# A change to a kernel

A Trainium2 kernel in Tile. Each change is traced through the code before it is run; then its result is given, and at the end why.

## The inputs

From the reference program:

~~~python
D_MODEL = 1024
BATCH = 1
SEQ = 256
DEPTH = 2
SGU_CHUNK = 128
SGU_GROUPS = 4
SGU_WIDTH = 512
SGU_GROUP_W = SGU_WIDTH // SGU_GROUPS
SSM_WIDTH = 512
SSM_GROUP = 16
SSM_GROUPS = SSM_WIDTH // SSM_GROUP
SSM_STATE = 64
DT_MIN = 0.001
DT_MAX = 0.1
ATT_HEADS = 8
HEAD_DIM = 64
ATT_WIDTH = ATT_HEADS * HEAD_DIM
MOBA_BLOCK = 256
MOBA_TOPK = 3
Q_CHUNK = 128
N_BRANCH = 3
IN_COLS = 2 * SGU_WIDTH + SSM_WIDTH + 3 * ATT_WIDTH + N_BRANCH * D_MODEL
D_FF = -(-8 * D_MODEL // (3 * 256)) * 256
DN_ALPHA = (2 * DEPTH) ** 0.25
DN_BETA = (8 * DEPTH) ** -0.25
LN_EPS = 1e-5
NEG_INF = -1e30
kernel_name = "gated_hybrid_gmlp_s5_moba_deepnorm"
~~~

The reference program's inputs, by name, type and shape:

~~~text
x: float32 [1, 256, 1024]
w_in: float32 [2, 1024, 6144]
sgu_ln_g: float32 [2, 512]
sgu_ln_b: float32 [2, 512]
sgu_w: float32 [2, 4, 128, 128]
sgu_b: float32 [2, 4, 128]
ssm_lambda_re: float32 [2, 32, 64]
ssm_lambda_im: float32 [2, 32, 64]
ssm_log_dt: float32 [2, 32]
ssm_b_re: float32 [2, 32, 64, 16]
ssm_b_im: float32 [2, 32, 64, 16]
ssm_c_re: float32 [2, 32, 16, 64]
ssm_c_im: float32 [2, 32, 16, 64]
ssm_d: float32 [2, 512]
glu_w: float32 [2, 512, 512]
glu_b: float32 [2, 512]
w_branch_a: float32 [2, 512, 1024]
w_branch_b: float32 [2, 512, 1024]
w_branch_c: float32 [2, 512, 1024]
w_out: float32 [2, 1024, 1024]
ln1_g: float32 [2, 1024]
ln1_b: float32 [2, 1024]
ffn_w1: float32 [2, 1024, 2816]
ffn_w3: float32 [2, 1024, 2816]
ffn_w2: float32 [2, 2816, 1024]
ln2_g: float32 [2, 1024]
ln2_b: float32 [2, 1024]
~~~

## The kernel

This version passes the check below. Parts that the changes do not touch are left out, as marked.

~~~python
import math
from collections import deque
from contextlib import ExitStack
import concourse.bass as bass
import concourse.tile as tile
from concourse import mybir
from concourse._compat import with_exitstack
from concourse.masks import make_identity
F32 = mybir.dt.float32
F32R = mybir.dt.float32r
I32 = mybir.dt.int32
AF = mybir.ActivationFunctionType
OP = mybir.AluOpType
AX = mybir.AxisListType
P = 128
D = 1024
S = 256
DEPTH = 2
KD = D // P
FFT = 22
ALPHA = (2 * DEPTH) ** 0.25
EPS = 1e-5
GC = 0.044715
GS = math.sqrt(2.0 / math.pi)
# ... lines 25 to 40 stand in the diff
    plan += [("in_as", 3072 + D + 512 * c, q) for c in range(2) for q in range(4)]
    plan += [("glu", m, 0) for m in range(2)]
# ... lines 43 to 59 stand in the diff
class Weights:
    def __init__(self, nc, pool, wts):
        self.nc, self.pool, self.wts = nc, pool, wts
        self.n = DEPTH * NPC
        self.raw, self.split = {}, {}
        self.nr = self.ns = self.at = 0
    def _raw(self, upto):
        while self.nr < min(upto, self.n):
            t = self.pool.tile([P, 1024], F32, tag="raw", name=f"raw{self.nr}", bufs=RAW)
            self.nc.sync.dma_start(t, self.wts[self.nr])
            self.raw[self.nr] = t
            self.nr += 1
    def _split(self, upto):
        nc = self.nc
        while self.ns < min(upto, self.n):
            i = self.ns
            self._raw(i + 1)
            t = self.raw.pop(i)
# ... lines 78 to 84 stand in the diff
            self._raw(i + 1 + LOOK_RAW)
    def get(self, what):
        assert PLAN[self.at % NPC][0] == what, (PLAN[self.at % NPC], what)
        self._split(self.at + 1 + LOOK_SP)
        r = self.split.pop(self.at)
        self.at += 1
        return r
@with_exitstack
def tile_hybrid_trunk(ctx: ExitStack, tc: tile.TileContext, x, xt, wts, prm, sbc, sgw, sgb, lng, sgl, out):
    nc = tc.nc
    V, A, G, T_ = nc.vector, nc.scalar, nc.gpsimd, nc.tensor
# ... lines 96 to 109 stand in the diff
    prs = cp.tile([P, 56 * DEPTH], F32, name="prs")
    nc.sync.dma_start(prs, prm)
    xtmp = [wp.tile([P, 1024], F32, tag="raw", name=f"xt{i}", bufs=RAW) for i in range(2)]
    for t in range(2):
        nc.sync.dma_start(xtmp[t], xt[t])
    W._raw(2)
    ident = cp.tile([P, P], F32, name="ident")
    make_identity(nc, ident)
    dist = cp.tile([P, 384], F32, name="dist")
    G.iota(dist[:, 0:128], pattern=[[-1, 128]], base=0, channel_multiplier=1, allow_small_or_imprecise_dtypes=True)
    G.iota(dist[:, 128:384], pattern=[[-1, 256]], base=128, channel_multiplier=1, allow_small_or_imprecise_dtypes=True)
    G.affine_select(dist[:, 0:128], dist[:, 0:128], pattern=[[-1, 128]], compare_op=OP.is_ge, fill=BIG,
                    base=0, channel_multiplier=1)
    G.affine_select(dist[:, 128:384], dist[:, 128:384], pattern=[[-1, 256]], compare_op=OP.is_ge, fill=BIG,
                    base=128, channel_multiplier=1)
    mhalf = cp.tile([P, 1], F32, name="mhalf")
    G.memset(mhalf, -0.5)
    def split_x(src, t, k0):
        hi = xT[:, 0, k0:k0 + 4, t * P:(t + 1) * P]
        A.activation(hi, src, AF.Copy)
        V.tensor_tensor(xT[:, 1, k0:k0 + 4, t * P:(t + 1) * P], src, hi.bitcast(F32), OP.subtract)
# ... lines 131 to 133 left out
    W._split(2)
    for t in range(2):
        nc.sync.dma_start(xres[t], x[t])
    NS = DEPTH * 16
    par = {n: cp.tile([P, NS], F32, name="par_" + n) for n in ("r", "c", "s", "cr", "ci")}
    d_half = cp.tile([P, 4 * DEPTH], F32, name="d_half")
    gb_half = cp.tile([P, 4 * DEPTH], F32, name="gb_half")
    def ssm_params():
# ... lines 142 to 144 left out
        scr = work("gq", name="scr", bufs=3)
# ... lines 146 to 152 left out
        ta, tb, tcc, td, te, dt, th, em, two, sn = (free.pop() for _ in range(10))
        ti = free.pop().bitcast(I32)
        magic = 12582912.0
        def horner(o, z, cs):
            ts(o, z, cs[0], OP.mult)
            for c in cs[1:]:
                stt(o, o, c, z, OP.add, OP.mult)
        def exp_parts(z):
            ts(ta, z, 89.0, OP.min, -104.0, OP.max)
            ts(tb, ta, 1.0 / math.log(2.0), OP.mult, magic, OP.add)
            ts(tb, tb, magic, OP.subtract)
            stt(ta, tb, -0.693359375, ta, OP.mult, OP.add)
            stt(ta, tb, 2.12194440e-4, ta, OP.mult, OP.add)
            horner(em, ta, [1.0 / math.factorial(k) for k in range(8, 0, -1)])
            ts(tb, tb, 128.0, OP.min, -127.0, OP.max)
            ts(ti, tb, 127.0, OP.add, 8388608.0, OP.mult)
            return ti.bitcast(F32)
        two = exp_parts(ldt)
        stt(dt, em, 1.0, two, OP.add, OP.mult)
# ... lines 172 to 174 left out
        stt(par["r"], em, 1.0, two, OP.add, OP.mult)
        tt(em, em, two, OP.mult)
        stt(em, two, 1.0, em, OP.subtract, OP.add)
        ts(ta, th, 0.5, OP.mult)
        ts(tb, ta, 1.0 / math.pi, OP.mult, magic, OP.add)
        ts(tb, tb, magic, OP.subtract)
        for c in (3.140625, 9.67502593994140625e-4, 1.509957990978376432e-7):
            stt(ta, tb, -c, ta, OP.mult, OP.add)
# ... lines 183 to 185 left out
        stt(sn, sn, 1.0, ta, OP.add, OP.mult)
        horner(td, tb, [(-1) ** k / f(2 * k) for k in range(8, 0, -1)])
        stt(td, td, 1.0, sn, OP.add, OP.mult)
        ts(par["s"], td, 2.0, OP.mult)
        stt(sn, sn, -2.0, sn, OP.mult, OP.mult)
        ts(par["c"], sn, 1.0, OP.add)
        tt(em, em, par["c"], OP.mult)
        tt(em, em, sn, OP.add)
# ... lines 194 to 196 left out
        tt(ta, ta, tb, OP.add)
        V.reciprocal(te, ta)
        tt(ta, em, lre, OP.mult)
        tt(tb, td, lim, OP.mult)
        tt(ta, ta, tb, OP.add)
        tt(par["cr"], ta, te, OP.mult)
        tt(ta, td, lre, OP.mult)
        tt(tb, em, lim, OP.mult)
        tt(ta, ta, tb, OP.subtract)
        tt(par["ci"], ta, te, OP.mult)
    ssm_params()
    cpad = cp.tile([P, 2, 16, 32], F32, name="cpad")
    G.memset(cpad, 0.0)
    def mm(o, l, r, start, stop):
        T_.matmul(o, l, r, start=start, stop=stop, skip_group_check=True)
    def mm3(o, wh, wl, ah, al, start, stop, w_moves):
        prods = ((wh, ah), (wh, al), (wl, ah))
# ... lines 214 to 225 stand in the diff
            h, l = pcs[q]
            for kk in range(2):
                k = 2 * q + kk
                mm3(outs[t], h[:, 512 * kk:512 * kk + 512], l[:, 512 * kk:512 * kk + 512],
                    lhs(0, k, t), lhs(1, k, t), k == 0, k == ktiles - 1, True)
        if order == "kt":
            for q in range(npc):
# ... lines 233 to 244 stand in the diff
        return xT[:, part, k, t * P:(t + 1) * P]
    def w_stationary(what, o):
        h, l = W.get(what)
        for k in range(KD):
            mm3(o, h[:, P * k:P * k + P], l[:, P * k:P * k + P], xT[:, 0, k, :], xT[:, 1, k, :],
                k == 0, k == KD - 1, False)
        tick()
    def gelu2(o, src, half=False):
        shp = list(src.shape)
        sqv = work("gq", name="gq", bufs=3)[:, :math.prod(shp[1:])]
        if len(shp) == 3:
            sqv = sqv.rearrange("p (a b) -> p a b", a=shp[1])
        A.activation(sqv, src, AF.Square, scale=math.sqrt(GC * (4 if half else 1)))
# ... lines 258 to 280 stand in the diff
            V.scalar_tensor_tensor(y[:, c], y[:, c], rs, gb[1][:, c], OP.mult, OP.add)
            if last:
# ... lines 283 to 289 stand in the diff
    def bcast(dst, src, n):
        nc.sync.dma_start(dst, bass.AP(tensor=src.tensor, offset=src.offset, ap=[[0, P], [1, n]]))
    def br_tiles(name):
        return [sp.tile([P, 4, S], F32R, tag="br" + s, name=name + s, bufs=2) for s in "hl"]
    def ssm_prep(l):
        bst = work("tg", name="bst", bufs=4).rearrange("p (c i h) -> p c i h", c=2, i=16)
        nc.sync.dma_start(bst.rearrange("p c i h -> p (c i h)"), sbc[l, 0])
        cst = work("tg", name="cst", bufs=4).rearrange("p (c i h) -> p c i h", c=2, i=16)
        nc.sync.dma_start(cst.rearrange("p c i h -> p (c i h)"), sbc[l, 1])
        bb = sp.tile([P, 2, 16, 32], F32, tag="kT", name="bb")
        G.memset(bb, 0.0)
        bq = work("gq", (P, 2, 16, 16), name="bq", bufs=3)
        lc = slice(16 * l, 16 * l + 16)
        bc = {n: par[n][:, lc].unsqueeze(2).to_broadcast([P, 16, 16]) for n in ("cr", "ci")}
        for c in range(2):
            G.tensor_tensor(bq[:, 0], bst[:, 0], bc["cr" if c == 0 else "ci"], OP.mult)
            G.tensor_tensor(bq[:, 1], bst[:, 1], bc["ci" if c == 0 else "cr"], OP.mult)
            for q in range(2):
                pr = slice(64 * q, 64 * q + 64)
                G.tensor_tensor(bb[pr, c, :, 16 * q:16 * q + 16], bq[pr, 0], bq[pr, 1],
                                OP.subtract if c == 0 else OP.add)
        tab = sp.tile([P, 16, 2, P], F32, tag="tab", name="tab")
# ... lines 312 to 314 left out
        while m < P:
            w = min(16, 256 // m)
            for i in range(0, 16, w):
                ii = slice(i, i + w)
                cm = tab[:, ii, 0:1, m - 1:m].to_broadcast([P, w, 2, m])
                sm = tab[:, ii, 1:2, m - 1:m].to_broadcast([P, w, 2, m])
                n = tab[:, ii, :, m:2 * m]
                u = sp.tile([P, 512], F32, tag="tabt", name="tabt", bufs=1)[:, :w * 2 * m]
                u = u.rearrange("p (i c t) -> p i c t", i=w, c=2)
                E = V if l == 0 and (i // w) % 2 == 0 else G
                E.tensor_tensor(u, tab[:, ii, :, 0:m], sm, OP.mult)
                E.tensor_tensor(n, tab[:, ii, :, 0:m], cm, OP.mult)
                E.tensor_tensor(n[:, :, 0], n[:, :, 0], u[:, :, 1], OP.subtract)
                E.tensor_tensor(n[:, :, 1], n[:, :, 1], u[:, :, 0], OP.add)
            m *= 2
        for c in range(2):
            for q in range(2):
                G.tensor_scalar(cpad[64 * q:64 * q + 64, c, :, 16 * q:16 * q + 16], cst[64 * q:64 * q + 64, c],
                                0.5 if c == 0 else -0.5, None, OP.mult)
# ... lines 334 to 340 stand in the diff
                V.tensor_tensor(bt[1][:, c], b, bt[0][:, c].bitcast(F32), OP.subtract)
# ... lines 342 to 347 stand in the diff
        sg_b = work("tg", name="sg_b", bufs=4)
        bcast(sg_g, sgl[l, 0], 512)
        bcast(sg_b, sgl[l, 1], 512)
        wtr = sp.tile([P, 4, P], F32, tag="wtr", name="wtr")
        nc.sync.dma_start(wtr, sgw[l])
        G.affine_select(wtr, wtr, pattern=[[0, 4], [1, P]], compare_op=OP.is_ge, fill=0.0,
# ... lines 354 to 380 stand in the diff
            cs = [tab[:, i, c, :].unsqueeze(1).unsqueeze(1).to_broadcast([P, 2, 2, P]) for c in range(2)]
            a1 = work("sa", (P, 2, 2, P))
            a2 = work("sb", (P, 2, 2, P))
            v = work("sv", (P, 2, 2, P))
            b = b.rearrange("p c (h s) -> p c h s", h=2)
            V.tensor_tensor(a1, b, cs[0], OP.mult)
            V.tensor_tensor(a2, b, cs[1], OP.mult)
            G.tensor_tensor(v[:, 0], a1[:, 0], a2[:, 1], OP.add)
            G.tensor_tensor(v[:, 1], a1[:, 1], a2[:, 0], OP.subtract)
            ss[i] = (cs, v)
        def ssm_scan(i):
            cs, v = ss[i]
            g = work("sg", (P, 2, 2, P), bufs=1)
            rb = par["r"][:, 16 * l + i:16 * l + i + 1].to_broadcast([P, P])
            for c in range(2):
                V.tensor_tensor_scan(g[:, c, 0], rb, v[:, c, 0], 0.0, OP.mult, OP.add)
            ini = sp.tile([P, 2, 2], F32, tag="ini", name="ini", bufs=2)
            e = g[:, :, 0, P - 1]
            V.tensor_scalar(ini[:, 0], e, tab[:, i, 1, P - 1:P], None, OP.mult)
            V.scalar_tensor_tensor(ini[:, 1, 0:1], e[:, 0:1], tab[:, i, 0, P - 1:P], ini[:, 0, 1:2], OP.mult, OP.subtract)
            V.scalar_tensor_tensor(ini[:, 1, 1:2], e[:, 1:2], tab[:, i, 0, P - 1:P], ini[:, 0, 0:1], OP.mult, OP.add)
            for c in range(2):
                V.tensor_tensor_scan(g[:, c, 1], rb, v[:, c, 1], ini[:, 1, c:c + 1], OP.mult, OP.add)
            a1 = work("sa", (P, 2, 2, P))
            a2 = work("sb", (P, 2, 2, P))
            h = work("sv", (P, 2, 2, P))
            V.tensor_tensor(a1, g, cs[0], OP.mult)
            V.tensor_tensor(a2, g, cs[1], OP.mult)
            G.tensor_tensor(h[:, 0], a1[:, 0], a2[:, 1], OP.subtract)
            G.tensor_tensor(h[:, 1], a1[:, 1], a2[:, 0], OP.add)
            ss[i] = h
        ys = {}
        def ssm_y(i):
# ... lines 414 to 420 stand in the diff
                          tile_position=(0, 32 * r))
            if r == 3:
                xh = work("gx", (P, S), bufs=1)
                dd = d_half[:, 4 * l + j:4 * l + j + 1]
# ... lines 425 to 446 stand in the diff
        brc = br_tiles("brc")
        at, atp = {}, {}
# ... lines 449 to 455 stand in the diff
            V.scalar_tensor_tensor(sc, dist, -(2.0 ** -(h + 1)), b[:, 0:384], OP.mult, OP.add)
            st = sp.tile([P, 3, 2], F32, tag="ast", name="ast", bufs=2)
            seg = [sc[:, 0:128], sc[:, 128:384]]
            for i in range(2):
                V.tensor_reduce(st[:, 0, i:i + 1], seg[i], AX.X, OP.max, negate=True)
            for i in range(2):
                A.activation(seg[i], seg[i], AF.Exp, bias=st[:, 0, i:i + 1], accum_out=st[:, 1, i:i + 1])
            V.reciprocal(st[:, 2], st[:, 1])
            for i in range(2):
                G.tensor_scalar(seg[i], seg[i], st[:, 2, i:i + 1], None, OP.mult)
            at[h] = sc
# ... lines 467 to 479 stand in the diff
            T_.matmul(po[:, 0:256], vt[0][:, hc], pt[:, 0:256], start=True, stop=False, skip_group_check=True,
                      tile_position=tp)
            T_.matmul(po[:, 128:256], vt[1][:, hc], pt[:, 256:384], start=False, stop=True, skip_group_check=True,
                      tile_position=tp)
# ... lines 484 to 538 stand in the diff
                A.activation(g, pg[t], AF.Tanh, scale=0.5)
                tg.append(g)
            return tg
        def merge(t, c, tg, ps, first):
            cc = slice(512 * c, 512 * c + 512)
            if first:
                V.scalar_tensor_tensor(merged[t][:, cc], tg, 1.0, ps, OP.add, OP.mult)
            else:
                V.scalar_tensor_tensor(tg, tg, 1.0, ps, OP.add, OP.mult)
# ... lines 548 to 571 stand in the diff
                    mm3(b[:, m, :], h_[:, c0:c0 + P], l_[:, c0:c0 + P], zt[0][:, k, :], zt[1][:, k, :],
                        k == 0, k == 3, False)
            t = work("gq", (P, 2, S), name="gl", bufs=3)
            for m in range(2):
                mi = 2 * m2 + m
                A.activation(t[:, m], b[:, m], AF.Tanh, scale=0.5, bias=gb_half[:, 4 * l + mi:4 * l + mi + 1])
            mc = slice(2 * m2, 2 * m2 + 2)
# ... lines 579 to 621 stand in the diff
        for i in range(2):
            bcast(gb2[i], lng[l, 1, i], D)
        def swi(o, p1, p3):
            t = work("sa", name="swt")
            V_in = t.rearrange("p (a b) -> p a b", a=p1.shape[1]) if len(p1.shape) == 3 else t
            A.activation(V_in, p1, AF.Tanh, scale=0.5)
            V.scalar_tensor_tensor(V_in, V_in, 1.0, p1, OP.add, OP.mult)
            V.tensor_tensor(o, V_in, p3, OP.mult)
        hT = {}
# ... lines 631 to 639 stand in the diff
            hh = work("sb", name="hh")
# ... lines 641 to 668 stand in the diff
            if i % 2 == 0:
                hc = br_tiles("hc")
            hh = work("sb", (P, 2, S), name="hh2")
            swi(hh, pp[0], pp[1])
            s = slice(2 * (i % 2), 2 * (i % 2) + 2)
            A.activation(hc[0][:, s, :], hh, AF.Copy, scale=0.5)
# ... lines 675 to 695 stand in the diff
    a = {k: np.asarray(v) for k, v in inp.items()}
    f = np.float32
    r = {}
    x = a["x"][0]
    r["x"] = np.ascontiguousarray(x.reshape(2, P, D))
    r["xt"] = np.ascontiguousarray(x.reshape(2, P, KD, P).transpose(0, 3, 2, 1).reshape(2, P, D))
    wts = np.empty((DEPTH * NPC, P, 1024), f)
    n = 0
    def act_st(w, c, q):
        return w[256 * q:256 * q + 256, c:c + 512].reshape(2, P, 512).transpose(1, 0, 2).reshape(P, 1024)
    def w_st(w, c):
        return w[:, c:c + P].reshape(-1, P, P).transpose(1, 0, 2).reshape(P, -1)
    for l in range(DEPTH):
        for what, c, q in PLAN:
            if what == "in_as":
                v = act_st(a["w_in"][l], c, q)
            elif what == "in_ws":
                v = w_st(a["w_in"][l], c)
            elif what in ("bra", "brb", "brc"):
                v = act_st(a["w_branch_" + what[2]][l], c, q)
            elif what == "glu":
                v = np.concatenate([w_st(a["glu_w"][l], P * (2 * c + m)) for m in range(2)], 1)
            elif what == "out":
                v = act_st(a["w_out"][l], c, q)
            elif what in ("w1as", "w3as"):
                v = act_st(a["ffn_" + what[:2]][l], c, q)
            elif what in ("w1", "w3"):
                v = w_st(a["ffn_" + what][l], P * c)
# ... lines 724 to 728 left out
    def states(z):
        return z.reshape(DEPTH, 16, P).transpose(2, 0, 1).reshape(P, DEPTH * 16)
    def chans(z):
        return z.reshape(DEPTH, 4, P).transpose(2, 0, 1).reshape(P, DEPTH * 4)
# ... lines 733 to 735 left out
    b = np.stack([a["ssm_b_re"], a["ssm_b_im"]], 1).reshape(DEPTH, 2, 16, P, 16).transpose(0, 3, 1, 2, 4)
    c = np.stack([a["ssm_c_re"], a["ssm_c_im"]], 1).reshape(DEPTH, 2, 16, 2, 16, 64)
    c = c.transpose(0, 3, 5, 1, 2, 4).reshape(DEPTH, P, 2, 16, 16)
    r["sbc"] = np.ascontiguousarray(np.stack([b, c], 1).reshape(DEPTH, 2, P, 512))
    r["sgw"] = np.ascontiguousarray(a["sgu_w"].transpose(0, 3, 1, 2))
    r["sgb"] = np.ascontiguousarray(a["sgu_b"].reshape(DEPTH, 512))
# ... lines 742 to 745 left out
def kernel(**inputs):
# ... lines 747 to 753 left out
    for name in _ARGS:
        v = data[name]
        arrays[f"in_{name}_dram"] = v
        args.append(nc.dram_tensor(f"in_{name}_dram", v.shape, _mybir.dt.from_np(v.dtype), kind="ExternalInput").ap())
    args.append(nc.dram_tensor("out_0_dram", (S, D), _mybir.dt.float32, kind="ExternalOutput").ap())
# ... lines 759 to 761 left out
    return r.results[0]["out_0_dram"].reshape(1, S, D)
~~~

## The check

Each version is built for the chip and then run in the instruction-level simulator with its race detector on. The run must end, and the outputs must be finite and agree with the reference within bounds. A version can fail by a data race, a semaphore race, a deadlock, NaN or inf, wrong values, a read of memory that it has not written, or a refusal by the build. The simulator fills memory that was never written with NaN and refuses most reads of bytes that still belong to an earlier tile. Tile gives a tile its slot at its first write; tiles of one tag take their slots in the order in which the code first writes them, while other ready work may be reordered; a deadlock over slots is found when the kernel is built.

## Change 1, to the kernel above

~~~diff
--- before.py
+++ after.py
@@ -25,16 +25,23 @@
 BIG = 2.56e32
 RAW, NSP = 4, 6
 LOOK_RAW, LOOK_SP = 4, 2
-POOL_LO = 0
+SSM_AT, SSM_STEP = 8, 2.7
+ATT_AT, ATT_STEP, ATT_LAG = 24, 1.7, 1.5
+ON_POOL = (2, 3, 72, 73)
+MANUAL = True
+W2_STEP = (3, 2, 2, 2, 2, 2, 2, 2, 1)
+def on_pool(i):
+    i %= NPC
+    return i in ON_POOL or 8 <= i < 56 and i % 3 == 2
 def piece_plan():
     plan = []
     plan += [("in_as", 2560, q) for q in range(4)]
     plan += [("in_ws", 1024 + P * m, 0) for m in range(4)]
+    plan += [("in_as", 512, q) for q in range(4)]
+    plan += [("in_ws", P * m, 0) for m in range(4)]
     plan += [("in_ws", 2048 + P * m, 0) for m in range(4)]
     plan += [("in_ws", 1536 + P * m, 0) for m in range(4)]
-    plan += [("in_as", 512, q) for q in range(4)]
-    plan += [("in_ws", P * m, 0) for m in range(4)]
-    for b in (2, 0):
+    for b in (0, 2):
         for c in range(2):
             plan += [("in_as", 3072 + b * D + 512 * c, q) for q in range(4)]
             plan += [("br" + "abc"[b], 512 * c, q) for q in range(2)]
@@ -43,17 +50,13 @@
     plan += [("brb", 512 * c, q) for c in range(2) for q in range(2)]
     plan += [("out", 512 * c, q) for c in range(2) for q in range(4)]
     plan += [("w1as", 0, q) for q in range(4)] + [("w3as", 0, q) for q in range(4)]
-    w2next = 0
+    done = 0
     for i in range(9):
         m = 4 + 2 * i
         plan += [("w1", m, 0), ("w1", m + 1, 0), ("w3", m, 0), ("w3", m + 1, 0)]
-        if i == 0:
-            plan += [("w2", kk, 0) for kk in range(4)]
-            w2next = 4
-        else:
-            plan += [("w2", kk, 0) for kk in range(w2next, w2next + 2)]
-            w2next += 2
-    plan += [("w2", kk, 0) for kk in range(w2next, FFT)]
+        plan += [("w2", kk, 0) for kk in range(done, done + W2_STEP[i])]
+        done += W2_STEP[i]
+    plan += [("w2", kk, 0) for kk in range(done, FFT)]
     return plan
 PLAN = piece_plan()
 NPC = len(PLAN)
@@ -78,7 +81,7 @@
             hi = self.pool.tile([P, 1024], F32R, tag="whi", name=f"whi{i}", bufs=NSP)
             lo = self.pool.tile([P, 1024], F32R, tag="wlo", name=f"wlo{i}", bufs=NSP)
             nc.scalar.activation(hi, t, AF.Copy)
-            eng = nc.gpsimd if POOL_LO and i % POOL_LO == POOL_LO - 1 else nc.vector
+            eng = nc.gpsimd if on_pool(i) else nc.vector
             eng.tensor_tensor(lo, t, hi.bitcast(F32), OP.subtract)
             self.split[i] = (hi, lo)
             self.ns += 1
@@ -96,14 +99,18 @@
     cp = ctx.enter_context(tc.tile_pool(name="cp", bufs=1))
     wp = ctx.enter_context(tc.tile_pool(name="wp", bufs=1))
     sp = ctx.enter_context(tc.tile_pool(name="sp", bufs=1))
-    ps_acc = ctx.enter_context(tc.tile_pool(name="psacc", bufs=4, space=bass.MemoryType.PSUM))
-    ps_mm = ctx.enter_context(tc.tile_pool(name="psmm", bufs=4, space=bass.MemoryType.PSUM))
+    psum = ctx.enter_context(tc.tile_pool(name="pp", bufs=1, space=bass.MemoryType.PSUM))
     def work(tag, shape=(P, 512), name=None, bufs=2):
         return sp.tile(list(shape), F32, tag=tag, name=name or tag, bufs=bufs)
-    def acc(name):
-        return ps_acc.tile([P, 512], F32, tag="acc", name=name)
-    def mmb(name):
-        return ps_mm.tile([P, 512], F32, tag="mm", name=name)
+    if MANUAL:
+        ctx.enter_context(tc.manual_schedule())
+    turn = {}
+    def bank(group, name):
+        n = turn.get(group, 0)
+        turn[group] = n + 1
+        return psum.tile([P, 512], F32, tag=f"b{group[n % len(group)]}", name=name)
+    AS, WS, SD, PY, ACC = (0, 1, 2), (3, 4), (5, 6), (7,), (0, 1, 2, 7)
+    FF, XT, PV = (3, 4, 5, 6), (5, 6), (4,)
     W = Weights(nc, wp, wts)
     xT = cp.tile([P, 2, KD, S], F32R, name="xT")
     xres = [cp.tile([P, D], F32, name=f"xres{t}") for t in range(2)]
@@ -214,12 +221,15 @@
         for n, (w, a) in enumerate(prods):
             l, r = (a, w) if w_moves else (w, a)
             mm(o, l, r, start and n == 0, stop and n == 2)
-    side = deque()
-    def tick(n=1):
-        for _ in range(n):
-            if side:
-                side.popleft()()
-    def act_stationary(what, lhs, ktiles, outs, order="kt", ticks=1):
+    side = []
+    def at_piece(n, f):
+        side.append((n, len(side), f))
+        side.sort(key=lambda e: e[:2])
+    def tick():
+        n = W.at % NPC or NPC
+        while side and side[0][0] <= n:
+            side.pop(0)[2]()
+    def act_stationary(what, lhs, ktiles, outs, order="kt", mid=None):
         npc = ktiles // 2
         pcs = []
         def go(q, t):
@@ -233,12 +243,14 @@
                 pcs.append(W.get(what))
                 go(q, 0)
                 go(q, 1)
-                tick(ticks)
+                tick()
         else:
             for q in range(npc):
                 pcs.append(W.get(what))
                 go(q, 0)
-                tick(ticks)
+                tick()
+            if mid:
+                mid()
             for q in range(npc):
                 go(q, 1)
     def x_lhs(part, k, t):
@@ -258,23 +270,24 @@
         V.scalar_tensor_tensor(sqv, sqv, 1.0, src, OP.add, OP.mult)
         A.activation(sqv, sqv, AF.Tanh, scale=GS * (2 if half else 1))
         V.scalar_tensor_tensor(o, sqv, 1.0, src, OP.add, OP.mult)
-    def rstd_of(y, n, eps, name):
-        st = sp.tile([P, 2, 6], F32, tag="bst", name="bst", bufs=2)
-        for i in range(n // 512):
-            V.bn_stats(st[:, i, :], y[:, 512 * i:512 * i + 512])
+    def rstd_of(st, eps):
         mv = sp.tile([P, 2], F32, tag="mv", name="mv", bufs=2)
-        V.bn_aggr(mv, st[:, :n // 512, :])
+        V.bn_aggr(mv, st)
         ve = sp.tile([P, 1], F32, tag="ve", name="ve", bufs=2)
         G.tensor_scalar(ve, mv[:, 1:2], eps, None, OP.add)
         rs = sp.tile([P, 1], F32, tag="rs", name="rs", bufs=2)
         G.tensor_tensor(rs, ve, mhalf, OP.pow)
         return mv[:, 0:1], rs
-    def layer_norm(t, pss, gb, last):
+    lns = {}
+    def ln_half(t, h, ps):
+        c = slice(512 * h, 512 * h + 512)
+        if h == 0:
+            lns[t] = sp.tile([P, 2, 6], F32, tag="bst", name="bst", bufs=2)
+        V.scalar_tensor_tensor(xres[t][:, c], xres[t][:, c], ALPHA, ps, OP.mult, OP.add)
+        V.bn_stats(lns[t][:, h, :], xres[t][:, c])
+    def ln_fin(t, gb, last):
         y = xres[t]
-        for h in range(2):
-            c = slice(512 * h, 512 * h + 512)
-            V.scalar_tensor_tensor(y[:, c], y[:, c], ALPHA, pss[h], OP.mult, OP.add)
-        mu, rs = rstd_of(y, D, EPS, "ln")
+        mu, rs = rstd_of(lns.pop(t), EPS)
         for h in range(2):
             c = slice(512 * h, 512 * h + 512)
             V.scalar_tensor_tensor(y[:, c], y[:, c], mu, gb[0][:, c], OP.subtract, OP.mult)
@@ -283,7 +296,7 @@
                 nc.sync.dma_start(out[t * P:(t + 1) * P, c], y[:, c])
     def x_transpose(t):
         for h in range(2):
-            b = mmb("xtp").rearrange("p (k s) -> p k s", k=4)
+            b = bank(XT, "xtp").rearrange("p (k s) -> p k s", k=4)
             for k in range(4):
                 T_.transpose(b[:, k, :], xres[t][:, 512 * h + P * k:512 * h + P * k + P], ident)
             split_x(b, t, 4 * h)
@@ -334,7 +347,7 @@
         def b_transpose():
             bt = [cp.tile([P, 2, 4, P], F32R, tag="bt" + s, name="bt" + s) for s in "hl"]
             for c in range(2):
-                b = mmb("btp").rearrange("p (j s) -> p j s", j=4)
+                b = bank(WS, "btp").rearrange("p (j s) -> p j s", j=4)
                 for j in range(4):
                     T_.transpose(b[:, j, :], bb[:, c, 4 * j:4 * j + 4, :].rearrange("p i h -> p (i h)"), ident)
                 A.activation(bt[0][:, c], b, AF.Copy)
@@ -342,6 +355,7 @@
             return bt
         return b_transpose, tab
     prep = ssm_prep(0)
+    late = None
     for l in range(DEPTH):
         b_transpose, tab = prep
         sg_g = work("tg", name="sg_g", bufs=4)
@@ -354,27 +368,27 @@
                         base=0, channel_multiplier=-1)
         sgbt = sp.tile([P, 4, P], F32, tag="sgbt", name="sgbt")
         bcast(sgbt.rearrange("p g t -> p (g t)"), sgb[l], 512)
-        pv = [acc(f"pv{t}") for t in range(2)]
-        act_stationary("in_as", x_lhs, KD, pv, order="tk")
+        pv = [bank(AS, f"pv{t}") for t in range(2)]
+        act_stationary("in_as", x_lhs, KD, pv, order="tk", mid=late)
         vt = [sp.tile([P, 512], F32, tag=f"vt{t}", name=f"vt{t}") for t in range(2)]
         for t in range(2):
             A.activation(vt[t], pv[t], AF.Copy)
         uT = [sp.tile([P, 4, S], F32R, tag="uT" + s, name="uT" + s) for s in "hl"]
         for m2 in range(2):
-            b = mmb("pu").rearrange("p (m s) -> p m s", m=2)
+            b = bank(WS, "pu").rearrange("p (m s) -> p m s", m=2)
             for m in range(2):
                 w_stationary("in_ws", b[:, m, :])
             uh = uT[0][:, 2 * m2:2 * m2 + 2, :]
             A.activation(uh, b, AF.Copy)
             V.tensor_tensor(uT[1][:, 2 * m2:2 * m2 + 2, :], b, uh.bitcast(F32), OP.subtract)
         bt = b_transpose()
-        zt = br_tiles("z")
+        zt = []
         zf = sp.tile([P, 4, S], F32, tag="zf", name="zf")
         ss = {}
         def ssm_bu(i):
             j, r = divmod(i, 4)
             rr = slice(32 * r, 32 * r + 32)
-            b = mmb("pbu").rearrange("p (c s) -> p c s", c=2)
+            b = bank(SD, "pbu").rearrange("p (c s) -> p c s", c=2)
             for c in range(2):
                 mm3(b[:, c, :], bt[0][rr, c, j, :], bt[1][rr, c, j, :], uT[0][rr, j, :], uT[1][rr, j, :],
                     True, True, False)
@@ -414,7 +428,7 @@
             j, r = divmod(i, 4)
             h = ss.pop(i)
             if r == 0:
-                ys[j] = mmb("py")
+                ys[j] = bank(PY, "py")
             o = ys[j][32 * r:32 * r + 32, 0:S]
             for c in range(2):
                 T_.matmul(o, cpad[:, c, i, :], h[:, c].rearrange("p h s -> p (h s)"), start=c == 0, stop=c == 1, skip_group_check=True,
@@ -425,22 +439,53 @@
                 V.scalar_tensor_tensor(xh, uT[0][:, j, :].bitcast(F32), dd, ys[j][:, 0:S], OP.mult, OP.add)
                 V.scalar_tensor_tensor(xh, uT[1][:, j, :].bitcast(F32), dd, xh, OP.mult, OP.add)
                 gelu2(zf[:, j, :], xh, half=True)
-                A.activation(zt[0][:, j, :], zf[:, j, :], AF.Copy)
-                V.tensor_tensor(zt[1][:, j, :], zf[:, j, :], zt[0][:, j, :].bitcast(F32), OP.subtract)
-        for i in range(19):
-            if i < 16:
-                side.append(lambda i=i: ssm_bu(i))
-            def rest(i=i):
-                if 1 <= i <= 16:
-                    ssm_scan(i - 1)
-                if i >= 3:
-                    ssm_y(i - 3)
-            side.append(rest)
+        def z_split(j):
+            if not zt:
+                zt.extend(br_tiles("z"))
+            A.activation(zt[0][:, j, :], zf[:, j, :], AF.Copy)
+            V.tensor_tensor(zt[1][:, j, :], zf[:, j, :], zt[0][:, j, :].bitcast(F32), OP.subtract)
+        for i in range(16):
+            at_piece(SSM_AT + SSM_STEP * i, lambda i=i: ssm_bu(i))
+            at_piece(SSM_AT + SSM_STEP * (i + 0.5), lambda i=i: ssm_scan(i))
+            at_piece(SSM_AT + SSM_STEP * (i + 1.2), lambda i=i: ssm_y(i))
+        for j in range(4):
+            at_piece(max(37 + j, SSM_AT + SSM_STEP * (4 * j + 4.2)), lambda j=j: z_split(j))
+        psv = [bank(AS, f"psv{t}") for t in range(2)]
+        act_stationary("in_as", x_lhs, KD, psv)
+        vv = sp.tile([P, 2, 512], F32, tag="mrg", name="vv", bufs=2)
+        for t in range(2):
+            y = vv[:, t, :]
+            gelu2(y, psv[t])
+            st = sp.tile([P, 2, 6], F32, tag="bst", name="bst", bufs=2)
+            V.bn_stats(st[:, 0, :], y)
+            mu, rs = rstd_of(st[:, 0:1, :], 4 * EPS)
+            V.scalar_tensor_tensor(y, y, mu, sg_g, OP.subtract, OP.mult)
+            V.scalar_tensor_tensor(y, y, rs, sg_b, OP.mult, OP.add)
+        uu = sp.tile([P, 4, S], F32, tag="mrg", name="uu", bufs=2)
+        for m2 in range(2):
+            b = bank(WS, "psu").rearrange("p (m s) -> p m s", m=2)
+            for m in range(2):
+                w_stationary("in_ws", b[:, m, :])
+            gelu2(uu[:, 2 * m2:2 * m2 + 2, :], b)
+        bra = br_tiles("bra")
+        def sgu_mix(t):
+            b = bank(SD, "pmx").rearrange("p (g t) -> p g t", g=4)
+            for g in range(4):
+                T_.matmul(b[:, g, :], vv[:, t, P * g:P * g + P], wtr[:, g, :], start=True, stop=True,
+                          skip_group_check=True)
+            tm = work("gq", (P, 4, P), name="sgm", bufs=3)
+            V.tensor_tensor(tm, b, sgbt, OP.add)
+            tcs = slice(t * P, t * P + P)
+            V.scalar_tensor_tensor(tm, uu[:, :, tcs], 0.5, tm, OP.mult, OP.mult)
+            A.activation(bra[0][:, :, tcs], tm, AF.Copy)
+            V.tensor_tensor(bra[1][:, :, tcs], tm, bra[0][:, :, tcs].bitcast(F32), OP.subtract)
+        at_piece(20, lambda: sgu_mix(0))
+        at_piece(22, lambda: sgu_mix(1))
         kT = sp.tile([P, 4, S], F32, tag="kT", name="kT")
         qT = sp.tile([P, 4, S], F32, tag="qT", name="qT")
         for dst, sc in ((kT, 1.0), (qT, 0.125)):
             for m2 in range(2):
-                b = mmb("pkq").rearrange("p (m s) -> p m s", m=2)
+                b = bank(WS, "pkq").rearrange("p (m s) -> p m s", m=2)
                 for m in range(2):
                     w_stationary("in_ws", b[:, m, :])
                 A.activation(dst[:, 2 * m2:2 * m2 + 2, :], b, AF.Copy, scale=sc)
@@ -449,7 +494,7 @@
         def att_s(h):
             m, o = divmod(h, 2)
             rr = slice(64 * o, 64 * o + 64)
-            b = mmb("pss")
+            b = bank(SD, "pss")
             T_.matmul(b[:, 0:128], qT[rr, m, 0:P], kT[rr, m, 0:P], start=True, stop=True, skip_group_check=True)
             T_.matmul(b[:, 128:384], qT[rr, m, P:S], kT[rr, m, :], start=True, stop=True, skip_group_check=True)
             sc = work("as", (P, 384))
@@ -467,13 +512,13 @@
         def att_v(h):
             m, o = divmod(h, 2)
             sc = at.pop(h)
-            b = mmb("ppt")
+            b = bank(SD, "ppt")
             for i in range(3):
                 T_.transpose(b[:, P * i:P * i + P], sc[:, P * i:P * i + P], ident)
             pt = work("at", (P, 384), bufs=1)
             A.activation(pt, b[:, 0:384], AF.Copy)
             if o == 0:
-                atp[m] = mmb("ppv")
+                atp[m] = bank(PV, "ppv")
             po = atp[m][64 * o:64 * o + 64]
             hc = slice(64 * h, 64 * h + 64)
             tp = (0, 64 * o)
@@ -484,55 +529,13 @@
             if o == 1:
                 A.activation(brc[0][:, m, :], atp[m][:, 0:S], AF.Copy)
                 V.tensor_tensor(brc[1][:, m, :], atp[m][:, 0:S], brc[0][:, m, :].bitcast(F32), OP.subtract)
-        side2 = []
-        for h in range(9):
-            def f(h=h):
-                if h < 8:
-                    att_s(h)
-                if h >= 1:
-                    att_v(h - 1)
-            side2.append(f)
-        old = list(side)
-        side.clear()
-        while old or side2:
-            if old:
-                side.append(old.pop(0))
-            if side2:
-                side.append(side2.pop(0))
-        psv = [acc(f"psv{t}") for t in range(2)]
-        act_stationary("in_as", x_lhs, KD, psv, ticks=2)
-        vv = sp.tile([P, 2, 512], F32, tag="mrg", name="vv", bufs=2)
-        for t in range(2):
-            y = vv[:, t, :]
-            gelu2(y, psv[t])
-            mu, rs = rstd_of(y, 512, 4 * EPS, "sg")
-            V.scalar_tensor_tensor(y, y, mu, sg_g, OP.subtract, OP.mult)
-            V.scalar_tensor_tensor(y, y, rs, sg_b, OP.mult, OP.add)
-        uu = sp.tile([P, 4, S], F32, tag="mrg", name="uu", bufs=2)
-        for m2 in range(2):
-            b = mmb("psu").rearrange("p (m s) -> p m s", m=2)
-            for m in range(2):
-                w_stationary("in_ws", b[:, m, :])
-                tick()
-            gelu2(uu[:, 2 * m2:2 * m2 + 2, :], b)
-        bra = br_tiles("bra")
-        def sgu_mix(t):
-            b = mmb("pmx").rearrange("p (g t) -> p g t", g=4)
-            for g in range(4):
-                T_.matmul(b[:, g, :], vv[:, t, P * g:P * g + P], wtr[:, g, :], start=True, stop=True,
-                          skip_group_check=True)
-            tm = work("gq", (P, 4, P), name="sgm", bufs=3)
-            V.tensor_tensor(tm, b, sgbt, OP.add)
-            tcs = slice(t * P, t * P + P)
-            V.scalar_tensor_tensor(tm, uu[:, :, tcs], 0.5, tm, OP.mult, OP.mult)
-            A.activation(bra[0][:, :, tcs], tm, AF.Copy)
-            V.tensor_tensor(bra[1][:, :, tcs], tm, bra[0][:, :, tcs].bitcast(F32), OP.subtract)
-        for t in range(2):
-            side.insert(2 + 4 * t, lambda t=t: sgu_mix(t))
-        merged = [None, None]
+        for h in range(8):
+            at_piece(ATT_AT + ATT_STEP * h, lambda h=h: att_s(h))
+            at_piece(ATT_AT + ATT_STEP * h + ATT_LAG, lambda h=h: att_v(h))
+        merged = [sp.tile([P, D], F32, tag="mrg", name=f"mg{t}", bufs=2) for t in range(2)]
         def gates(c):
-            pg = [acc(f"pg{t}") for t in range(2)]
-            act_stationary("in_as", x_lhs, KD, pg, ticks=1)
+            pg = [bank(AS, f"pg{t}") for t in range(2)]
+            act_stationary("in_as", x_lhs, KD, pg)
             tg = []
             for t in range(2):
                 g = work("tg", name=f"tg{t}", bufs=4)
@@ -548,24 +551,19 @@
                 G.tensor_tensor(merged[t][:, cc], merged[t][:, cc], tg, OP.add)
         def br_lhs(br):
             return lambda part, k, t: br[part][:, k, t * P:(t + 1) * P]
-        for n, (b, br) in enumerate((("c", brc), ("a", bra))):
+        for n, (b, br) in enumerate((("a", bra), ("c", brc))):
             for c in range(2):
                 tg = gates(c)
-                pb = [acc(f"pb{t}") for t in range(2)]
-                if n == 0 and c == 0:
-                    while side and len(side) > 0 and any_att(side):
-                        tick()
-                    merged = [sp.tile([P, D], F32, tag="mrg", name=f"mg{t}", bufs=2) for t in range(2)]
-                act_stationary("br" + b, br_lhs(br), 4, pb, ticks=1)
+                pb = [bank(AS, f"pb{t}") for t in range(2)]
+                act_stationary("br" + b, br_lhs(br), 4, pb)
                 for t in range(2):
                     merge(t, c, tg[t], pb[t], n == 0)
         tgb = [gates(c) for c in range(2)]
-        while side:
-            tick()
+        assert not side
         brb = br_tiles("brb")
         for m2 in range(2):
             h_, l_ = W.get("glu")
-            b = mmb("pglu").rearrange("p (m s) -> p m s", m=2)
+            b = bank(WS, "pglu").rearrange("p (m s) -> p m s", m=2)
             for m in range(2):
                 for k in range(4):
                     c0 = (4 * m + k) * P
@@ -579,43 +577,44 @@
             V.scalar_tensor_tensor(t, t, 1.0, zf[:, mc, :], OP.add, OP.mult)
             A.activation(brb[0][:, mc, :], t, AF.Copy, scale=0.5)
             V.scalar_tensor_tensor(brb[1][:, mc, :], t, 0.5, brb[0][:, mc, :].bitcast(F32), OP.mult, OP.subtract)
-        pcs = []
-        pb = {}
-        for t in range(2):
-            for c in range(2):
-                pb[t, c] = acc(f"pbb{t}{c}")
-                for q in range(2):
-                    if t == 0:
-                        pcs.append(W.get("brb"))
-                    h_, l_ = pcs[2 * c + q]
-                    for kk in range(2):
-                        k = 2 * q + kk
-                        cs = slice(512 * kk, 512 * kk + 512)
-                        mm3(pb[t, c], h_[:, cs], l_[:, cs], brb[0][:, k, t * P:(t + 1) * P],
-                            brb[1][:, k, t * P:(t + 1) * P], k == 0, k == 3, True)
-                merge(t, c, tgb[c][t], pb[t, c], False)
         def m_transpose(t, h):
-            b = mmb("mtp").rearrange("p (k s) -> p k s", k=4)
+            b = bank(WS, "mtp").rearrange("p (k s) -> p k s", k=4)
             for k in range(4):
                 T_.transpose(b[:, k, :], merged[t][:, 512 * h + P * k:512 * h + P * k + P], ident)
             ks, tcs = slice(4 * h, 4 * h + 4), slice(t * P, t * P + P)
             A.activation(xT[:, 0, ks, tcs], b, AF.Copy, scale=0.5)
             V.scalar_tensor_tensor(xT[:, 1, ks, tcs], b, 0.5, xT[:, 0, ks, tcs].bitcast(F32), OP.mult, OP.subtract)
-        for t in range(2):
-            for h in range(2):
-                m_transpose(t, h)
+        pcs = []
+        def branch_b(t, c):
+            o = bank(AS, f"pbb{t}{c}")
+            for q in range(2):
+                if t == 0:
+                    pcs.append(W.get("brb"))
+                h_, l_ = pcs[2 * c + q]
+                for kk in range(2):
+                    k = 2 * q + kk
+                    cs = slice(512 * kk, 512 * kk + 512)
+                    mm3(o, h_[:, cs], l_[:, cs], brb[0][:, k, t * P:(t + 1) * P],
+                        brb[1][:, k, t * P:(t + 1) * P], k == 0, k == 3, True)
+            merge(t, c, tgb[c][t], o, False)
+        branch_b(0, 0)
+        branch_b(0, 1)
+        branch_b(1, 0)
+        m_transpose(0, 0)
+        branch_b(1, 1)
+        m_transpose(0, 1)
         gb1 = [sp.tile([P, D], F32, tag="mrg", name=f"ln1{i}", bufs=2) for i in range(2)]
         for i in range(2):
             bcast(gb1[i], lng[l, 0, i], D)
-        po = {}
         for c in range(2):
-            o2 = [acc(f"po{t}{c}") for t in range(2)]
-            act_stationary("out", x_lhs, KD, o2, order="tk")
+            o2 = [bank(AS, f"po{t}{c}") for t in range(2)]
+            act_stationary("out", x_lhs, KD, o2, order="tk",
+                           mid=(lambda: (m_transpose(1, 0), m_transpose(1, 1))) if c == 0 else None)
             for t in range(2):
-                po[t, c] = o2[t]
+                ln_half(t, c, o2[t])
         for t in range(2):
-            layer_norm(t, [po[t, 0], po[t, 1]], gb1, False)
-            x_transpose(t)
+            ln_fin(t, gb1, False)
+        x_transpose(0)
         if l + 1 < DEPTH:
             prep = ssm_prep(l + 1)
         gb2 = [sp.tile([P, D], F32, tag="mrg", name=f"ln2{i}", bufs=2) for i in range(2)]
@@ -631,9 +630,9 @@
         h0 = br_tiles("h0")
         for i in range(4):
             hT[i] = (h0, i)
-        p1 = [mmb(f"p1{t}") for t in range(2)]
-        act_stationary("w1as", x_lhs, KD, p1, order="tk")
-        p3 = [mmb(f"p3{t}") for t in range(2)]
+        p1 = [bank(FF, f"p1{t}") for t in range(2)]
+        act_stationary("w1as", x_lhs, KD, p1, order="tk", mid=lambda: x_transpose(1))
+        p3 = [bank(FF, f"p3{t}") for t in range(2)]
         act_stationary("w3as", x_lhs, KD, p3, order="tk")
         hs = []
         for t in range(2):
@@ -641,28 +640,28 @@
             swi(hh, p1[t], p3[t])
             hs.append(hh)
         for t in range(2):
-            b = mmb("htp").rearrange("p (k s) -> p k s", k=4)
+            b = bank(XT, "htp").rearrange("p (k s) -> p k s", k=4)
             for k in range(4):
                 T_.transpose(b[:, k, :], hs[t][:, P * k:P * k + P], ident)
             tcs = slice(t * P, t * P + P)
             A.activation(h0[0][:, :, tcs], b, AF.Copy, scale=0.5)
             V.scalar_tensor_tensor(h0[1][:, :, tcs], b, 0.5, h0[0][:, :, tcs].bitcast(F32), OP.mult, OP.subtract)
-        a2 = {(t, c): acc(f"f{t}{c}") for t in range(2) for c in range(2)}
-        def w2_tok(kk, t, pc):
+        a2 = {(t, c): bank(ACC, f"f{t}{c}") for t in range(2) for c in range(2)}
+        def w2_part(kk, t, c, pc):
             tiles, i = hT[kk]
-            for c in range(2):
-                cs = slice(512 * c, 512 * c + 512)
-                mm3(a2[t, c], pc[0][:, cs], pc[1][:, cs], tiles[0][:, i, t * P:(t + 1) * P],
-                    tiles[1][:, i, t * P:(t + 1) * P], kk == 0, kk == FFT - 1, True)
+            cs = slice(512 * c, 512 * c + 512)
+            mm3(a2[t, c], pc[0][:, cs], pc[1][:, cs], tiles[0][:, i, t * P:(t + 1) * P],
+                tiles[1][:, i, t * P:(t + 1) * P], kk == 0, kk == FFT - 1, True)
         def w2_piece(kk):
             pc = W.get("w2")
             for t in range(2):
-                w2_tok(kk, t, pc)
+                for c in range(2):
+                    w2_part(kk, t, c, pc)
         done = 0
         for i in range(9):
             pp = []
             for w in ("w1", "w3"):
-                b = mmb("p" + w).rearrange("p (m s) -> p m s", m=2)
+                b = bank(FF, "p" + w).rearrange("p (m s) -> p m s", m=2)
                 for m in range(2):
                     w_stationary(w, b[:, m, :])
                 pp.append(b)
@@ -675,21 +674,21 @@
             V.scalar_tensor_tensor(hc[1][:, s, :], hh, 0.5, hc[0][:, s, :].bitcast(F32), OP.mult, OP.subtract)
             for k in range(2):
                 hT[4 + 2 * i + k] = (hc, 2 * (i % 2) + k)
-            for _ in range(4 if i == 0 else 2):
+            for _ in range(W2_STEP[i]):
                 w2_piece(done)
                 done += 1
         last = []
-        for kk in range(done, FFT):
-            last.append(W.get("w2"))
-            w2_tok(kk, 0, last[-1])
-        for kk in range(done, FFT):
-            w2_tok(kk, 1, last[kk - done])
         for t in range(2):
-            layer_norm(t, [a2[t, 0], a2[t, 1]], gb2, l == DEPTH - 1)
-            if l < DEPTH - 1:
-                x_transpose(t)
-def any_att(side):
-    return True
+            for c in range(2):
+                for n, kk in enumerate(range(done, FFT)):
+                    if t == c == 0:
+                        last.append(W.get("w2"))
+                    w2_part(kk, t, c, last[n])
+                ln_half(t, c, a2[t, c])
+            ln_fin(t, gb2, l == DEPTH - 1)
+        if l < DEPTH - 1:
+            x_transpose(0)
+            late = lambda: x_transpose(1)
 _ARGS = ["x", "xt", "wts", "prm", "sbc", "sgw", "sgb", "lng", "sgl"]
 def layout(inp):
     import numpy as np
~~~

### Trace

1. The diff, hunk by hunk.
 - Constants: event positions, `ON_POOL`, `MANUAL = True`, `W2_STEP`. The piece plan is reordered: `bra` before `brc`, SGU pieces moved to 8-15.
 - `_split`: some `lo` subtracts go to GpSimd.
 - Pools: two PSUM pools of 4 become one pool with tags `b0`..`b7`, `bufs=1`. `turn` counts per group. `tc.manual_schedule()` is entered.
 - `at_piece`/`tick`: events are keyed by piece number. `mid` is added to `act_stationary`.
 - `rstd_of`, `ln_half`, `ln_fin` replace `layer_norm`.
 - Banks are renamed at `xtp`, `btp`, `pv`, `pu`, `pbu`, `py`, `pkq`, `pss`, `ppt`, `ppv`. `z_split` becomes its own event, and the SGU code moves before K/Q.
 - Merge: `a` first. `branch_b` and `m_transpose` are interleaved, with `m_transpose(1, *)` in the `mid` of `out`.
 - FFN: `x_transpose(1)` in the `mid` of `w1as`, `w2_part`, and the last four pieces per (t, c). `late` carries `x_transpose(1)` into the next layer.

2. GpSimd `lo`: are the operands legal? `t`, `hi` and `lo` are all SBUF tiles. The Trainium skill's PSUM page forbids GpSimd only PSUM. Legal.

3. Plan against gets. Positions: 0-3 v, 4-7 u, 8-11 psv, 12-15 psu, 16-19 K, 20-23 Q, 24-27 gate, 28-29 bra, 30-33, 34-35 bra, 36-39, 40-41 brc, 42-45, 46-47 brc, 48-55 gates b, 56-57 glu, 58-61 brb, 62-69 out. The code's gets follow this order. `W2_STEP` sums to 3+14+1 = 18, which leaves kk 18..21, four pieces. At i=1, kk 3 and 4 read `hT[3]` and `hT[4]`, both set. At i=8, kk 17 is set.

4. Weight slots, `NSP` 6. A "tk" call holds four pieces, and by its fourth get two more are split: six. The next get comes after the first piece's last matmul. `brb` and the last `w2` group count the same way.

5. Does an event run before its data exists? `att_s(0)` at 24 runs inside the last Q `w_stationary`, before the copy for m2=1, yet it reads only `qT[rr, 0]`, copied at m2=0. `att_v(7)` at 37.4 runs at n=38, before `brc` is read at 40. `z_split(3)` and `ssm_y(15)` share 8+2.7*16.2 = 51.74; the tie goes to the smaller `len(side)`, the `ssm_y`. For j=2 both sums round to 12.2. The last event runs at n=52, so `assert not side` holds.

6. Tag `br`, two slots, with `bra`, `brc` and `z`. First writes come at 20, then `att_v(1)` at 27.2, then z at 37. `bra` is last read by piece 35, before n=37. `brb` takes the slot of `brc`, and `h0` that of z. In the FFN, the i=2 tile replaces `h0`, whose kk 0-3 ended at i=1; i=4 replaces kk 4-7, ended by i=3 (done=9). These close.

7. Tag `sv`, two slots: bu0 at 8, scan0 at 9.35, bu1 at 10.7, y0 at 11.24, scan1 at 12.05. `h` of scan1 takes the slot of `h` of scan0 after y0. Closed.

8. Tag `mrg`, two slots. `gb1[1]` is broadcast before `m_transpose(1, 0)` and `(1, 1)`, which still read `merged[1]`. Does the sync queue then starve the kernel? At that point get(61) has split through 63 and requested raw through 67. Gets 62..65 split through 67, and those loads precede the broadcast on the queue. With per-engine order, the `mid` is reached and frees the slot. A builder that walks one global order would already stop here; the printed lines do not settle which.

9. Banks in layer 0. `FF = (3, 4, 5, 6)`: `p1` has turns 0, 1, banks 3 and 4. The `mid` `x_transpose(1)` uses both `XT` banks, 5 and 6. `p3` then has turns 2, 3, banks 5 and 6, after `split_x` has read them. No overlap.

10. Is `turn` the same at layer 1? It is made once, outside the layer loop, and printed lines never reset it. Layer 0 takes 2 (`p1`) + 2 (`p3`) + 9*2 = 22 turns of `FF`. 22 % 4 = 2, so in layer 1 `p1[0]` has tag `b5` and `p1[1]` tag `b6`.

11. The layer 1 `w1as` call. `go(q, 0)` for q 0..3 writes `p1[0]` in bank 5. Then `mid` runs `x_transpose(1)`, whose two `xtp` tiles take both `b5` and `b6`, whatever the parity of `XT`. The `b5` tile needs `p1[0]` released. The readers of `p1[0]` are in `swi`: `A.activation(V_in, p1, AF.Tanh, scale=0.5)` and the Vector multiply by `p1`. Both stand after `w1as` and `w3as`.

12. Can those readers run first? On ScalarE, the `split_x` copy `A.activation(hi, src, AF.Copy)` of the `b5` `xtp` tile precedes `swi`. That copy waits for the transposes, which wait for bank 5, which waits for `swi`. The PE queue has the same shape: the transposes stand before `go(q, 1)` and before all of `w3as`. The Trainium skill's PSUM page calls ScalarE and VectorE queues strict FIFO, and its TensorE page lets only LDWEIGHTS move ahead. A freely reordering scheduler could hoist the Tanh, since it needs only `p1[0]`, but `MANUAL = True` enters `manual_schedule()`, which by its name keeps the written order.

13. Other groups. `ACC` takes 4 turns per layer, so it always starts at bank 0. `PV` is bank 4, used after `pkq` ends and before `pglu`. `AS` tiles are read before their third successor is written. `late` runs in the v call with `pv` in `AS`, clear of 5 and 6.

14. Weighing. Values, ranges and operands trace cleanly. The cycle over bank 5 in layer 1 is met on every run that keeps written order, and step 8 adds a possible earlier one of the same kind. The forecast is a deadlock over slots, found at the build. The remaining doubt is how far `manual_schedule()` fixes the order.

Verdict before the run: it deadlocks (chance of passing: 12 in 100).

### Result

The version deadlocked.

~~~text
DeadlockException: Deadlock detected!
Tile xtp_7245 (needed by I-7246, InstMatmult from kernel.py::301) is waiting for a slot of tag 'b5' of pool 'pp' (bufs=1); all of that tag's slots are held by p10_7195.
Tile raw216_7289 (needed by I-7290, InstDMACopy from kernel.py::72) is waiting for a slot of tag 'raw' of pool 'wp' (bufs=4); all of that tag's slots are held by raw212_7201, raw213_7213, raw214_7225, raw215_7237.
If the tiles on a line above must be live at the same time, raise bufs= for their tag or give some of them another tag.
  line 758, in kernel: with _tile.TileContext(nc) as tc:
~~~

## Trying a fix

Steps 10 to 12 found this: xtp_7245 wants b5, held by p10_7195, the second layer's p1[0], because FF's turn carries over. raw216_7289 is the w3as load backed up behind it. Restarting FF's turn per layer mends it; no other printed group needs a fixed start.

~~~diff
--- before.py
+++ after.py
@@ -631,4 +631,5 @@
         for i in range(4):
             hT[i] = (h0, i)
+        turn[FF] = 0
         p1 = [bank(FF, f"p1{t}") for t in range(2)]
         act_stationary("w1as", x_lhs, KD, p1, order="tk", mid=lambda: x_transpose(1))
~~~

Both layers now place p1 in banks 3 and 4, leaving 5 and 6 to the transposes and then to p3, the arrangement that layer 0 already got through. The last mtp tiles in banks 3 and 4 are read before p1 needs them. No space is added. What remains is a wrong value or race that the build stop concealed; the traced values and event order make that unlikely. Chance of passing: 88 in 100.

The patched version passed the check.

The run confirms that restarting `FF` before `p1` ends the stop and that nothing behind it fails the check; the patched version was not run on a chip. The patch cures the fault for the check and gives up nothing of the change. One correction: `raw216` is not "the w3as load" but a `w3` piece, 216 - 136 = 80, requested by the first `w3as` get. Drawing `p1` from `WS` and `p3` from `XT` would also separate the banks (not run).

## Why change 1 failed

The rule is the slot rule behind the message, with the code's own counter: a `bufs=1` tag gives its slot to the next tile only after the last use of the earlier one, and here the last uses, the reads in `swi`, are written behind the waiting transposes.

Before the change, `mmb` drew from one tag with four slots, and `x_transpose(t)` stood after `layer_norm`, outside any call. Its tiles came before `p1` in the order of that tag, so its transposes never waited for that layer's `p1`.

On a chip. The build stops while the instructions are being ordered, so no program exists and nothing reaches a chip.

The trace in hindsight. The forecast was right. Steps 10 to 12 decided it, and the message confirms the tag and the holder. Step 12 rested on a guess, that `manual_schedule()` "by its name keeps the written order"; the deadlock fits that reading. Step 8 left open whether the `gb1[1]` broadcast, placed before `m_transpose(1, 0)`, could stop the build. The result settles it: the stop came at layer 1's `w1as`, past both layers' `gb1` broadcasts, and the patched version keeps those lines unchanged, so they are no fault. The trace did not foresee the `raw` line, though its step 8 arithmetic (splits through 63, loads through 67 after get 61) is the pattern that yields it.

To carry over. Where PSUM banks are dealt in rotation by a counter that lives across layers, compute its value modulo the group length at the start of each later layer, and check that no tile, in a `mid` hook or elsewhere, waits for a bank whose holder's last use is ordered behind that tile's own use.
